# A change to a kernel

A Trainium2 kernel in Tile. Each change is traced through the code before it is run; then its result is given, and at the end why.

## The inputs

From the reference program:

~~~python
D_MODEL = 1024
BATCH = 1
SEQ = 512
DEPTH = 2
GRID_W = 64
CTX_LEN = 256
HEAD_DIM = 64
MIX_WIDTH = D_MODEL
NA_WIDTH = MIX_WIDTH // 4
NA_HEADS = NA_WIDTH // HEAD_DIM
NA_WIN_ROWS = 8
NA_WIN_COLS = 16
SSD_WIDTH = MIX_WIDTH // 2
SSD_HEADDIM = 64
SSD_HEADS = SSD_WIDTH // SSD_HEADDIM
SSD_GROUPS = 2
SSD_HEADS_PER_GROUP = SSD_HEADS // SSD_GROUPS
SSD_STATE = 128
SSD_CONV = 5
SSD_CHUNK = 128
SSD_CONV_CH = SSD_WIDTH + 2 * SSD_GROUPS * SSD_STATE
GQA_WIDTH = MIX_WIDTH - NA_WIDTH - SSD_WIDTH
GQA_Q_HEADS = GQA_WIDTH // HEAD_DIM
GQA_KV_HEADS = GQA_Q_HEADS // 2
GQA_REP = GQA_Q_HEADS // GQA_KV_HEADS
Q_BLOCK = 128
ROPE_THETA = 10000.0
ROPE_PAIRS = HEAD_DIM // 4
NA_IN = 3 * NA_WIDTH
SSD_IN = SSD_WIDTH + SSD_CONV_CH + 2 * SSD_HEADS
GQA_IN = GQA_WIDTH + 2 * GQA_KV_HEADS * HEAD_DIM
IN_WIDTH = NA_IN + SSD_IN + GQA_IN
FFN_HIDDEN = -(-(8 * D_MODEL) // (3 * 256)) * 256
EPS = 1e-6
kernel_name = 'hybrid_na_ssd_gqa_dit_block'
def setup_inputs(seed: int = 0) -> dict:
    key = jax.random.key(seed)
    ks = jax.random.split(key, 26)
    f32 = jnp.float32
    L = DEPTH
    def nrm(k, shape, scale):
        return jax.random.normal(k, shape, f32) * scale
    dt0 = jnp.exp(jax.random.uniform(ks[12], (L, 2, SSD_HEADS), f32, math.log(1e-3), math.log(1e-1)))
    return {
        'x': nrm(ks[0], (BATCH, SEQ, D_MODEL), 1.0),
        'c': nrm(ks[1], (BATCH, D_MODEL), 1.0),
        'ctx': nrm(ks[2], (BATCH, CTX_LEN, D_MODEL), 1.0),
        'c_ctx': nrm(ks[3], (D_MODEL,), 1.0),
        'mod_w': nrm(ks[4], (L, D_MODEL, 6 * D_MODEL), 0.5 * D_MODEL ** -0.5),
        'mod_b': nrm(ks[5], (L, 6 * D_MODEL), 0.01),
        'norm_attn_w': 1.0 + nrm(ks[6], (L, D_MODEL), 0.05),
        'norm_ffn_w': 1.0 + nrm(ks[7], (L, D_MODEL), 0.05),
        'w_in': nrm(ks[8], (L, D_MODEL, IN_WIDTH), D_MODEL ** -0.5),
        'na_rpb': nrm(ks[9], (L, NA_HEADS, 2 * NA_WIN_ROWS - 1, 2 * NA_WIN_COLS - 1), 0.1),
        'ssd_conv_w': nrm(ks[10], (L, SSD_CONV, SSD_CONV_CH), SSD_CONV ** -0.5),
        'ssd_conv_b': nrm(ks[11], (L, SSD_CONV_CH), 0.01),
        'ssd_dt_bias': dt0 + jnp.log(-jnp.expm1(-dt0)),
        'ssd_a_log': jnp.log(jax.random.uniform(ks[13], (L, 2, SSD_HEADS), f32, 1.0, 16.0)),
        'ssd_d': 1.0 + nrm(ks[14], (L, SSD_HEADS), 0.05),
        'ssd_norm_w': 1.0 + nrm(ks[15], (L, SSD_WIDTH), 0.05),
        'q_norm_w': 1.0 + nrm(ks[16], (L, HEAD_DIM), 0.05),
        'k_norm_w': 1.0 + nrm(ks[17], (L, HEAD_DIM), 0.05),
        'w_out': nrm(ks[18], (L, MIX_WIDTH, D_MODEL), MIX_WIDTH ** -0.5),
        'ffn_w_gate': nrm(ks[19], (L, D_MODEL, FFN_HIDDEN), D_MODEL ** -0.5),
        'ffn_w_up': nrm(ks[20], (L, D_MODEL, FFN_HIDDEN), D_MODEL ** -0.5),
        'ffn_w_down': nrm(ks[21], (L, FFN_HIDDEN, D_MODEL), FFN_HIDDEN ** -0.5),
        'final_norm_w': 1.0 + nrm(ks[22], (D_MODEL,), 0.05),
    }
def setup_inputs(seed=0):
    import zlib
    import numpy as np
    out = dict(_drawn_inputs(seed))
    spreads = {}
    factors = {'mod_b': 3.386,
     'na_rpb': 35.344,
     'ssd_conv_b': 8.0,
     'ssd_d': 5.556,
     'ssd_norm_w': 3.674,
     'q_norm_w': 8.0,
     'k_norm_w': 8.0,
     'norm_ffn_w': 2.699}
    for name, (base, spread) in spreads.items():
        noise = np.random.default_rng([zlib.crc32(name.encode()), seed]).standard_normal(out[name].shape)
        drawn = base * np.exp(spread * noise) if base else spread * noise
        out[name] = __import__('jax').numpy.asarray(drawn.astype(out[name].dtype))
    for name, factor in factors.items():
        out[name] = (out[name] * factor).astype(out[name].dtype)
    return out
~~~

## The kernel

This version passes the check below. Parts that the changes do not touch are left out, as marked.

~~~python
import math
from contextlib import ExitStack
import concourse.bass as bass
import concourse.tile as tile
from concourse import mybir
from concourse._compat import with_exitstack
F32 = mybir.dt.float32
F32R = mybir.dt.float32r
AF = mybir.ActivationFunctionType
ALU = mybir.AluOpType
AX = mybir.AxisListType
P = 128
D = 1024
KB = 8
NX = 512
NC = 256
NT = NX + NC
NHID = 22
EPS = 1e-6
L = 2
WK = [1, 0, 6, 7, 2, 3, 4, 5]
UCFG = [(0, 42, 0.5, 44, 22, 46, 47, 48), (0, 28, 0.5, 30, 0, 31, 32, 33)]
@with_exitstack
def hybrid_kernel(ctx: ExitStack, tc: tile.TileContext, a, out, dbg=None):
    nc = tc.nc
    dbg = dbg or {}
    cst = ctx.enter_context(tc.tile_pool(name="cst", bufs=1))
    sb = ctx.enter_context(tc.tile_pool(name="sb", bufs=1))
    ps = ctx.enter_context(tc.tile_pool(name="ps", bufs=1, space=bass.MemoryType.PSUM))
    dr = ctx.enter_context(tc.tile_pool(name="dr", bufs=1, space=bass.MemoryType.DRAM))
    uid = [0]
    def nm(s):
        uid[0] += 1
        return f"{s}_{uid[0]}"
    def T(pool, tag, bufs, shape, dt=F32):
        return pool.tile(shape, dt, tag=tag, bufs=bufs, name=nm(tag))
    XT = ["KA", "KA", "KB", "KB", "QN", "QN", "QN", "QN"]
    HT = ["HY"] * 4 + ["HS"] * 4 + ["HZ"] * 4 + ["PHA"] * 2 + ["PHB"] * 2
    GT = ["GV"] * 2 + ["GX"] * 4 + ["GB"] * 2 + ["GT"] * 2 + ["GC"] * 2 + ["GK", "GR", "GR", "GR"]
    BUFS = {t: (XT + HT + GT).count(t) for t in XT + HT + GT}
    BUFS.update(XFB=2, YO=1, HD=1)
    def slot(tag, dt=F32, shape=(P, NT)):
        return T(sb, tag, BUFS[tag], list(shape), dt)
    def ma(shape=(P, 776), dt=F32):
        return T(sb, "MA", 2, list(shape), dt)
    def mb(shape=(P, 776), dt=F32):
        return T(sb, "MB", 2, list(shape), dt)
    def mc(shape, dt=F32):
        return T(sb, "MC", 1, list(shape), dt)
    def sa(shape=(P, 256), dt=F32):
        return T(sb, "SA", 2, list(shape), dt)
    def sb_(shape=(P, 256), dt=F32):
        return T(sb, "SB", 2, list(shape), dt)
    def tiny(n):
        if n <= 16:
            return T(sb, "tiny", 14, [P, n])
        return T(sb, "tiny36", 5, [P, n]) if n <= 36 else T(sb, "tiny96", 4, [P, n])
    def ps_s():
        return T(ps, "S", 2, [P, 1024])
    def ps_t():
        return T(ps, "PT", 2, [P, 512])
    def ps_sm():
        return T(ps, "sm", 2, [P, 512])
    class Split:
        def __init__(self):
            self.t = [ps_t(), None]
        def __getitem__(self, idx):
            c0, c1 = idx[1].start, idx[1].stop
            if c0 < 512:
                return self.t[0][:, c0:c1]
            if self.t[1] is None:
                self.t[1] = ps_sm()
            return self.t[1][:, c0 - 512 : c1 - 512]
    class Gap:
        def __init__(self, t):
            self.t = t
        def __getitem__(self, idx):
            c0, c1 = idx[1].start, idx[1].stop
            o = 0 if c0 < 512 else 4
            return self.t[:, c0 + o : c1 + o]
    WB = {"wr": 2, "wh": 3, "wl": 3, "vh": 2, "vl": 2}
    V = nc.vector
    S = nc.scalar
    G = nc.gpsimd
    PE = nc.tensor
    POW = G
    c0 = cst.tile([P, 146], F32, name="c0", tag="c0")
# ... lines 88 to 91 left out
    ones = cst.tile([P, P], F32, name="ones", tag="ones")
    V.memset(ones, 1.0)
    mhalf = cst.tile([P, 64], F32, name="mhalf", tag="mhalf")
    V.memset(mhalf, -0.5)
    def load_consts():
        ncol = a["cpk1"].shape[1]
        c1 = cst.tile([P, ncol], F32, name="c1", tag="c1")
        nc.scalar.dma_start(c1, a["cpk1"])
        nrow = a["crow"].shape[1]
        c2 = cst.tile([P, nrow], F32, name="c2", tag="c2")
        nc.scalar.dma_start(c2, a["crow"].to_broadcast([P, nrow]))
        pos = [0, 0]
        def take(i, n):
            t = (c1, c2)[i][:, pos[i] : pos[i] + n]
            pos[i] += n
            return t
        r = {}
        for k in ("mod_b", "naw", "nfw", "convw", "convb", "ssdnw"):
            n = {"mod_b": 48, "naw": 8, "nfw": 8, "convw": 40, "convb": 8, "ssdnw": 4}[k]
            r[k] = [take(0, n) for _ in range(L)]
        r["masks"] = take(0, 4 * P)
        r["nam"] = take(0, 144)
        r["cosT"] = take(0, 256)
        r["sinT"] = take(0, 256)
        for k, n in (("dtb", 16), ("alog", 16), ("dsk", 8), ("qnw", 64), ("knw", 64)):
            r[k] = [take(1, n) for _ in range(L)]
        for l in range(L):
            V.tensor_scalar_mul(r["convw"][l], r["convw"][l], 0.5)
            V.tensor_scalar_mul(r["convb"][l], r["convb"][l], 0.5)
            V.tensor_scalar_mul(r["qnw"][l], r["qnw"][l], 0.125)
            S.activation(r["alog"][l], r["alog"][l], AF.Exp)
            V.tensor_scalar_mul(r["alog"][l], r["alog"][l], -1.0)
        return r
    cs = cst.tile([P, KB, 32], F32, name="cs", tag="cs")
    V.memset(cs, 0.0)
    sg0 = tiny(16)
    S.activation(sg0, cv, AF.Silu)
    V.tensor_copy(cs[:, :, 0:2], sg0.rearrange("p (k v) -> p k v", v=2))
    modT = [[None] * 12 for _ in range(L)]
    def mod_loads(l, c, tags):
        w, k = [], 0
        for tag in tags:
            if tag in ("wh", "wl"):
                wt, n = T(sb, tag, WB[tag], [P, 2, 512]), 2
            else:
                wt, n = T(sb, tag, BUFS[tag], [P, 1, 512]), 1
            src = a["mod_w"][k * P : (k + n) * P, c * 512 : (c + 1) * 512]
            nc.sync.dma_start(wt, src.rearrange("(k p) n -> p k n", p=P))
            w += [wt[:, i, :] for i in range(n)]
            k += n
        return w
    def mod_chunk(l, c, w):
        pm = ps_s()
        for k in range(KB):
            j = k % 4
            PE.matmul(
                pm[32 * j : 32 * j + 32, 0:512], lhsT=cs[:, k, :], rhs=w[k],
                start=(k < 4), stop=(k >= 4), tile_position=(0, 32 * j),
            )
        pt = pm[:, 0:8]
        ms = [sa() for _ in range(2)]
        for hf in range(2):
            V.tensor_copy(ms[hf], pm[:, hf * 256 : hf * 256 + 256])
        for i in range(4):
            o = (i % 2) * P
            PE.matmul(pt[:, 2 * i : 2 * i + 2], lhsT=ms[i // 2][:, o : o + P], rhs=sel, start=True, stop=True)
        m = cst.tile([P, 4, 2], F32, name=f"mod{l}_{c}", tag=f"mod{l}_{c}")
        V.tensor_tensor(
            m, pt.rearrange("p (s v) -> p s v", v=2),
            mod_b[l][:, 4 * c : 4 * c + 4].unsqueeze(2).to_broadcast([P, 4, 2]), ALU.add,
        )
        modT[l][c] = m
    def mod_rows():
        r = []
        for i, tag in enumerate(("XFB", "XFB", "YO", "HD")):
            t = T(sb, tag, BUFS[tag], [P, 512])
            x = (ma, mb)[i % 2]([P, 512])
            nc.sync.dma_start(x, a["cvec"][:, i * 512 : i * 512 + 512].to_broadcast([P, 512]))
            S.activation(t, x, AF.Tanh, scale=0.5)
            V.scalar_tensor_tensor(t, t, 1.0, x, ALU.add, ALU.mult)
            S.activation(t, t, AF.Copy, scale=0.5)
            r.append(t)
        return r
    def mod_dots(l, c, rows, ptile, aside):
        acc = tiny(16)
        for b in range(4):
            src = a["mod_wT"][l, 4 * c + b]
            if not aside:
                w = T(sb, "wr", 2, [P, 1024])
                nc.sync.dma_start(w, src)
            for hf in range(2):
                hs_ = slice(hf * 512, hf * 512 + 512)
                if aside:
                    wv = slot("QN")[:, 0:512]
                    nc.sync.dma_start(wv, src[:, hs_])
                else:
                    wv = w[:, hs_]
                for v in range(2):
                    o = 8 * hf + 2 * b + v
                    x, p_ = rows[2 * v + hf], ptile() if v == 0 else wv
                    if aside:
                        G.tensor_tensor(out=p_, in0=wv, in1=x, op=ALU.mult)
                        S.activation(p_, p_, AF.Copy, accum_out=acc[:, o : o + 1])
                    else:
                        V.tensor_tensor_reduce(
                            out=p_, in0=wv, in1=x, scale=1.0, scalar=0.0, op0=ALU.mult, op1=ALU.add,
                            accum_out=acc[:, o : o + 1],
                        )
            if b < 3:
                yield
        V.tensor_tensor(acc[:, 0:8], acc[:, 0:8], acc[:, 8:16], ALU.add)
        m = cst.tile([P, 4, 2], F32, name=f"mod{l}_{c}", tag=f"mod{l}_{c}")
        V.tensor_tensor(
            m, acc[:, 0:8].rearrange("p (s v) -> p s v", v=2),
            mod_b[l][:, 4 * c : 4 * c + 4].unsqueeze(2).to_broadcast([P, 4, 2]), ALU.add,
        )
        modT[l][c] = m
        yield
    def mod_ap(l, which, d, v):
        return modT[l][which * 2 + d // 4][:, d % 4, v : v + 1]
    def scale_tiles(l, which, nw):
        res = []
        for i in range(2):
            c = which * 2 + i
            t = cst.tile([P, 4, 2], F32, name=f"sc{l}_{c}", tag=f"sc{l}_{c}")
            V.scalar_tensor_tensor(
                t, modT[l][c], 1.0, nw[:, 4 * i : 4 * i + 4].unsqueeze(2).to_broadcast([P, 4, 2]),
                ALU.add, ALU.mult,
            )
            res.append(t)
        return res
    def rsqrt_small(ssq, n, inv):
        v = tiny(n)
        V.tensor_scalar(out=v, in0=ssq, scalar1=inv, scalar2=EPS, op0=ALU.mult, op1=ALU.add)
        return rsqrt(v, n)
    def rsqrt(v, n):
        y = tiny(n)
        POW.tensor_tensor(out=y, in0=v, in1=mhalf[:, 0:n], op=ALU.pow)
        t = tiny(n)
        V.scalar_tensor_tensor(t, y, -0.5, y, ALU.mult, ALU.mult)
        V.tensor_tensor(t, t, v, ALU.mult)
        r = tiny(n)
        V.scalar_tensor_tensor(r, t, 1.5, y, ALU.add, ALU.mult)
        return r
    def parts(ntok):
        return [(0, 0, NX)] + ([(1, NX, NT)] if ntok > NX else [])
    def split(hi, lo, src, scale=None):
        if scale is None:
            S.activation(hi, src, AF.Copy)
            V.tensor_tensor(lo, src, hi.bitcast(F32), ALU.subtract)
        else:
            S.activation(hi, src, AF.Copy, scale=scale)
            V.scalar_tensor_tensor(lo, src, scale, hi.bitcast(F32), ALU.mult, ALU.subtract)
    def h_tiles():
        return [slot(HT[d], F32R) for d in range(KB)], [slot(HT[8 + d], F32R) for d in range(KB)]
    def spread(rstd, n):
        pb = ps_sm()
        for tb in range(n // P):
            PE.matmul(
                pb[:, tb * P : (tb + 1) * P], lhsT=rstd[:, tb : tb + 1].to_broadcast([P, P]),
                rhs=ident, start=True, stop=True,
            )
        pbs = T(sb, "pr", 3, [P, NX])[:, 0:n]
        S.activation(pbs, pb[:, 0:n], AF.Copy)
        return pbs
    def make_h(l, xT, h, pbs, part, shi, sc):
        v, c0, c1 = part
        n = c1 - c0
        for d in range(KB):
            aside = d in (2, 4, 6)
            t1 = (mb if aside else ma)([P, NX])[:, 0:n]
            hi, lo = h[0][d][:, c0:c1], h[1][d][:, c0:c1]
            s_ = sc[d // 4][:, d % 4, v : v + 1]
# ... lines 265 to 272 left out
    def load_w(src, n, to="w"):
        raw = T(sb, "wr", 2, [P, n])
        nc.sync.dma_start(raw, src)
        hi, lo = (T(sb, to + p_, WB[to + p_], [P, n], F32R) for p_ in "hl")
        S.activation(hi, raw, AF.Copy)
        V.tensor_tensor(lo, raw, hi.bitcast(F32), ALU.subtract)
        return hi, lo
    def proj_ws(pt, wh, wl, xh, xl, nk, segs, ks=None):
        order = ks or list(range(nk))
        for k in order:
            w0 = wh[:, k * P : (k + 1) * P]
            w1 = wl[:, k * P : (k + 1) * P]
            for i, (w, xx) in enumerate(((w0, xh[k]), (w0, xl[k]), (w1, xh[k]))):
                for c0, c1 in segs:
                    ins = PE.matmul(
                        pt[:, c0:c1], lhsT=w, rhs=xx[:, c0:c1],
                        start=(k == (0 if len(order) == 1 else order[0]) and i == 0),
                        stop=(k == (nk - 1 if len(order) == 1 else order[-1]) and i == 2),
                    )
        return ins.ins
    def proj_as(pt, ws, n, kper, xh, xl, t):
        for k in range(KB):
            wh, wl = ws[k // kper]
            o = (k % kper) * n
            h0, l0 = (z[k][:, t * P : (t + 1) * P] for z in (xh, xl))
            for i, (s, w) in enumerate(((h0, wh), (h0, wl), (l0, wh))):
                PE.matmul(
                    pt[:, 0:n], lhsT=s, rhs=w[:, o : o + n],
                    start=(k == 0 and i == 0), stop=(k == KB - 1 and i == 2),
                )
    def load_half(dst, src, r0, half, n):
        nc.sync.dma_start(dst[64 * half : 64 * half + 64, 0:n].bitcast(F32), src[r0 : r0 + 64, 0:n])
    def prep_q(src, r0, n):
        Q = slot("QN", F32R)
        for i in range(2):
            load_half(Q, src[i], r0, i, n)
        return Q
    def prep_k(src, r0):
        r = []
        for i in range(2):
            K = slot("KA" if i == 0 else "KB", F32R)
            for hf in range(2):
                load_half(K, src[i], r0, hf, NT)
            r.append(K)
        return r
    def attn(V2, xk, kts, qcols, bias, yout):
# ... lines 319 to 323 left out
        def scores(qk, j, qi):
# ... lines 325 to 327 left out
            for i, K in enumerate((K1, K2)):
# ... lines 329 to 332 left out
                PE.matmul(st[:, 512:768], lhsT=Q[:, q0 : q0 + P], rhs=K[:, 512:768], start=(i == 0), stop=(i == 1))
            m = ms[j, qi] = tiny(8)
            if bias is not None:
                if j not in t2:
                    t2[j] = bias(j)
                V.tensor_tensor_reduce(
# ... lines 339 to 350 left out
        def normalise(j, qi):
            m, p_ = ms[j, qi], pr[j, qi]
            V.reciprocal(m[:, 4:5], m[:, 3:4])
            G.tensor_scalar(out=p_, in0=p_, scalar1=m[:, 4:5], scalar2=1.0, op0=ALU.mult, op1=ALU.mult)
        def transposes(j, qi):
            t_ = ph[j, qi] = slot("PH" + "AB"[j], F32, (P, 6, P))
            for i in range(ng):
                n = min(3, nkt - 3 * i)
                pt = ps_t()
                for k in range(n):
                    kk = 3 * i + k
# ... lines 362 to 368 left out
        def values(qi):
            pv = ps_sm()
            for k in range(nkt):
                for j in range(2):
                    PE.matmul(
                        pv[64 * j : 64 * j + 64, 0:P], lhsT=V2(kts[k], j), rhs=ph[j, qi][:, k, :],
                        start=(k == 0), stop=(k == nkt - 1), tile_position=(0, 64 * j),
                    )
            yout(pv, qi)
        return [
            (lambda qk, j=j, qi=qi: scores(qk, j, qi), lambda j=j, qi=qi: normalise(j, qi),
             lambda j=j, qi=qi: transposes(j, qi), (lambda qi=qi: values(qi)) if j else None, j,
             (lambda j=j: t2.update({j: bias(j)})) if bias is not None and qi == 0 else None)
            for j in range(2) for qi in range(2)
        ]
    xT = [slot(t) for t in XT]
    ssq0 = tiny(12)
    def load_tok(tb):
        src = a["x"][tb * P : (tb + 1) * P, :] if tb < 4 else a["ctx"][(tb - 4) * P : (tb - 3) * P, :]
        for hf in range(2):
            pt = (ps_t if hf == 0 else ps_sm)()
            xin = (ma if hf == 0 else mb)([P, 512])
            nc.sync.dma_start(xin, src[:, hf * 512 : hf * 512 + 512])
            for i in range(4):
# ... lines 393 to 403 left out
    C = load_consts()
    mod_b, naw, nfw = C["mod_b"], C["naw"], C["nfw"]
    convb, ssdnw = C["convb"], C["ssdnw"]
    convw = [t.rearrange("p (b j) -> p b j", j=5) for t in C["convw"]]
    dtb, alog, dsk, qnw, knw = (C[k] for k in ("dtb", "alog", "dsk", "qnw", "knw"))
    mU, mL, mSL, mSU = (C["masks"][:, i * P : (i + 1) * P] for i in range(4))
    nam = C["nam"].rearrange("p (i c) -> p i c", i=3)
    cosT = C["cosT"].rearrange("p (t c) -> p t c", t=4)
    sinT = C["sinT"].rearrange("p (t c) -> p t c", t=4)
    mod_chunk(0, 0, mw[0])
    mod_chunk(0, 2, mw[1])
    for tb in range(4, 6):
        load_tok(tb)
    mw = [mod_loads(0, 1, ["wh", "wl", "XFB", "XFB", "YO", "HD"]), mod_loads(0, 3, HT[4:8] + HT[12:16])]
    ssq1 = tiny(6)
    rstd = []
    for c0, c1 in ((0, 4), (4, 6)):
        V.tensor_tensor(ssq1[:, c0:c1], ssq0[:, c0:c1], ssq0[:, 6 + c0 : 6 + c1], ALU.add)
        rstd.append(spread(rsqrt_small(ssq1[:, c0:c1], c1 - c0, 1.0 / D), (c1 - c0) * P))
    mod_chunk(0, 1, mw[0])
    mod_chunk(0, 3, mw[1])
    for l in range(L):
        last = l == L - 1
        ntok = NX if last else NT
        xsegs = [(0, NX)]
        asegs = [(0, NX), (NX, NT)]
        osegs = xsegs if last else asegs
        ntt = ntok // P
        xcp = [(0, 0, NX), (1, NX, NT)]
        tparts = [(0, 0, 256), (0, 256, NX)] if last else xcp
        sc1 = scale_tiles(l, 1, naw[l])
        hh, hl = h_tiles()
        for r_, part in zip(rstd, xcp):
            make_h(l, xT, (hh, hl), r_, part, 0, sc1)
        xsp = []
        def wblk(i):
            return load_w(a["w_blk"][l, i].rearrange("p k c -> p (k c)"), 1024)
        def spill(pt, n, name, scale, perm):
            if perm:
                hi, lo = ma([P, NT], F32R), mb([P, NT], F32R)
            else:
                hi, lo = (T(sb, "pr", 3, [P, NT], F32R) for _ in range(2))
            for c0, c1 in [(0, 512)] + ([(512, n)] if n > 512 else []):
                sv, hv, lv = pt[:, c0:c1], hi[:, c0:c1], lo[:, c0:c1]
                if perm and c0 == 0:
                    sv = sv.rearrange("p (r c) -> p c r", c=64)
                    hv, lv = (z.rearrange("p (c r) -> p c r", r=8) for z in (hv, lv))
                if scale == 1.0:
                    split(hv, lv, sv)
                else:
                    split(hv, lv, sv, scale)
            r = []
            for t in (hi, lo):
                d = dr.tile([P, NT], F32, name=nm(name), tag=nm(name))
                nc.scalar.dma_start(d[:, 0:n], t[:, 0:n].bitcast(F32))
                r.append(d)
            return r
        ws = [wblk(i) for i in range(2)]
        pts = [ps_s(), Split()]
        for seg in osegs:
            for k in range(KB):
                for w, pt in zip(ws, pts):
                    proj_ws(pt, w[0], w[1], hh, hl, KB, [seg], [k])
        for d in range(KB):
            t = dr.tile([P, NT], F32, name=nm("xsp"), tag=f"xsp{l}_{d}")
            nc.sync.dma_start(t[:, 0:ntok], xT[d][:, 0:ntok])
            xsp.append(t)
        nqk = [spill(pts[i], ntok, "nq", 0.125, True) for i in range(2)]
        md = iter(())
        if not last:
            rows = mod_rows()
            md = (
                0
                for c in range(4, 10)
                for _ in mod_dots(
                    0, c, rows, lambda: slot("KA")[:, 0:512], True
                )
            )
        step_md = lambda n: [next(md, None) for _ in range(n)]
        for i in range(2, 4):
            step_md(4)
            w = wblk(i)
            pt = ps_s()
            proj_ws(pt, w[0], w[1], hh, hl, KB, asegs)
            nqk.append(spill(pt, NT, "nk", 1.0, True))
        wv = [wblk(4 + b) for b in range(2)]
        wkv = []
        for i in range(3):
            k0, k1 = 3 * i, min(3 * i + 3, 8)
            src = a["w_kvdt"][l, :, k0:k1, :].rearrange("p k c -> p (k c)")
            wkv.append(load_w(src, (k1 - k0) * 272, "w" if i == 2 else "v"))
        Vn = []
        for b in range(2):
            step_md(4)
            w = wv[b]
            pt = ps_s()
            proj_ws(pt, w[0], w[1], hh, hl, KB, asegs)
            t = mb([P, NT])
            S.activation(
                t[:, 0:512].rearrange("p (c r) -> p c r", r=8), pt[:, 0:512].rearrange("p (r c) -> p c r", c=64),
                AF.Copy,
            )
            S.activation(t[:, 512:768], pt[:, 512:768], AF.Copy)
            vt = slot("GV", F32, (P, 6, P))
            for i in range(2):
                pt = ps_t()
                for k in range(3):
                    PE.transpose(pt[:, k * P : (k + 1) * P], t[:, (3 * i + k) * P : (3 * i + k + 1) * P], ident)
                V.tensor_copy(vt[:, 3 * i : 3 * i + 3, :], pt[:, 0:384].rearrange("p (t c) -> p t c", c=P))
            Vn.append(vt)
        ydr = [dr.tile([P, NT], F32, name=nm("ydr"), tag=nm("ydr")) for _ in range(4)]
        nhalf = 2 if last else 3
        def na_bias(h, half):
            t2 = slot("GR", F32, (P, 2, 48, 8))
            rp = a["rpb"][l, h]
            for i in range(2):
                r0 = 32 - 16 * (half + i)
                nc.sync.dma_start(t2[:, i], rp[:, r0 : r0 + 48, :])
            G.tensor_tensor(
                out=t2, in0=t2, in1=nam[:, half : half + 2].unsqueeze(3).to_broadcast([P, 2, 48, 8]), op=ALU.add
            )
            return [t2[:, i].rearrange("p c r -> p (c r)") for i in range(2)]
        def na_sets():
            for b in range(2):
                def prep(b=b):
                    return [(prep_q(nqk[b], 64 * j, ntok), *prep_k(nqk[2 + b], 64 * j)) for j in range(2)]
                def vsel(kt, j, b=b):
                    return Vn[b][:, kt, 64 * j : 64 * j + 64]
                units = []
                for half in range(nhalf):
                    yt = []
                    def yout(pv, qi, b=b, half=half, yt=yt):
                        if qi == 0:
                            yt.append(sb_())
                        yv = yt[0]
                        if half < 2:
                            yv = yv.rearrange("p (r c) -> p r c", r=8)
                            ov = yv.rearrange("p r c -> p c r")[:, 16 * qi : 16 * qi + 16, :]
                            S.activation(ov, pv[:, 0:P].rearrange("p (c r) -> p c r", r=8), AF.Copy)
                            ydst = ydr[b][:, 0:512].rearrange("p (r c) -> p r c", c=64)[:, :, 32 * half : 32 * half + 32]
                        else:
                            S.activation(yv[:, qi * P : qi * P + P], pv[:, 0:P], AF.Copy)
                            ydst = ydr[b][:, 512:768]
                        if qi == 1:
# ... lines 548 to 559 left out
        raws = [slot("GR", F32, (P, 6, P)) for _ in range(3)]
        ssr = tiny(36)
        if last:
            V.memset(ssr, 1.0)
        gqk = [None] * 3
        def head_in(pt, i, t):
            S.activation(raws[i][:, t, :], pt, AF.Copy)
            sq = sa([P, P])
            S.activation(sq, pt, AF.Square)
            o = 12 * i + 2 * t
            V.tensor_reduce(
                out=ssr[:, o : o + 2], in_=sq.rearrange("p (h c) -> p h c", c=64), op=ALU.add, axis=AX.X
            )
# ... lines 573 to 604 left out
        def head_tr(i, n):
            pt = Split()
            for t in range(n // P):
                PE.transpose(pt[:, t * P : (t + 1) * P], raws[i][:, t, :], ident)
            gqk[i] = spill(pt, n, "gq", 1.0, False)
        def p_kv():
            for t in range(6):
                pt = ps_sm() if t % 2 else ps_t()
                proj_as(pt, wkv, 272, 3, hh, hl, t)
                V.tensor_copy(Vg[:, t, :], pt[:, 128:256])
                V.tensor_tensor(dtr[:, t, :], pt[:, 256:272], dtb[l], ALU.add)
                head_in(pt[:, 0:P], 0, t)
                step_md(1)
        def p_q():
            wq = [load_w(a["w_q"][l, i].rearrange("p k c -> p (k c)"), 1024) for i in range(2)]
            for t in range(ntt):
                pt = ps_sm() if t % 2 else ps_t()
                proj_as(pt, wq, 256, 4, hh, hl, t)
                for i in range(2):
                    head_in(pt[:, i * P : (i + 1) * P], 1 + i, t)
                step_md(1)
        def gqa_sets():
            for g in range(2):
                def prep(g=g):
                    kk = prep_k(gqk[0], 64 * g)
                    return [(prep_q(gqk[1 + g], 64 * j, ntok), *kk) for j in range(2)]
                def vsel(kt, j, g=g):
                    return Vg[:, kt, 64 * g : 64 * g + 64]
                units = []
                for half in range(nhalf):
                    def yout(pv, qi, g=g, half=half):
                        k = 6 + g
                        if yh[k] is None:
                            yh[k], yl[k] = (mb([P, NT], F32R) if g else slot("GV", F32R) for _ in range(2))
                        o = 256 * half + P * qi
                        split(yh[k][:, o : o + P], yl[k][:, o : o + P], pv[:, 0:P])
# ... lines 641 to 647 left out
        def p_xbc(b):
            conly = last and b >= 6
            w = wblk(6 + b)
            pt = Gap(ps_s())
            proj_ws(pt, w[0], w[1], hh, hl, KB, xsegs if conly else asegs)
            pt = pt.t
            wid = 512 if conly else 772
            if not conly:
                V.memset(pt[:, 512:516], 0.0)
            ac = mb()
            S.activation(
                ac[:, 0:wid], pt[:, 0:wid], AF.Identity, scale=convw[l][:, b, 2:3], bias=convb[l][:, b : b + 1]
# ... lines 660 to 669 left out
            V.scalar_tensor_tensor(o[:, 0:512], th[:, 0:512], 1.0, ac[:, 0:512], ALU.add, ALU.mult)
            if not conly:
                V.scalar_tensor_tensor(o[:, 512:768], th[:, 516:772], 1.0, ac[:, 516:772], ALU.add, ALU.mult)
            if b >= 4:
                (BT, CT)[b // 6][b % 2] = o
            xb[b] = o
        def p_xtr(b):
            o = xb[b]
            if b < 6:
                if b >= 4:
                    Bs[b - 4] = slot("GB", F32, (P, 6, P))
                for i in range(2):
                    pt = ps_t()
                    for k in range(3):
                        t = 3 * i + k
# ... lines 685 to 691 left out
        zsp = [dr.tile([P, 6, 256], F32, name=nm("zsp"), tag=nm("zsp")) for _ in range(2)]
        def p_z(g):
            wz = [load_w(a["w_z"][l, g, i].rearrange("p k c -> p (k c)"), 1024, "w" if last and g else "v") for i in range(2)]
            for t in range(ntt):
                yield
                pt = ps_sm() if t % 2 else ps_t()
                proj_as(pt, wz, 256, 4, hh, hl, t)
                th = T(sb, "zt", 2, [P, 256])
                S.activation(th, pt[:, 0:256], AF.Tanh, scale=0.5)
                V.scalar_tensor_tensor(th, th, 1.0, pt[:, 0:256], ALU.add, ALU.mult)
                nc.scalar.dma_start(zsp[g][:, t, :], th)
            yield
        def decays():
            dtv = T(sb, "dtv", 1, [P, 6, 16])
            dA = T(sb, "dA", 1, [P, 6, 16])
            fl = lambda t: t.rearrange("p c h -> p (c h)")
            tmp = tiny(96)
            e1 = tiny(96)
            s1 = tiny(96)
            s2 = tiny(96)
            V.tensor_scalar_mul(tmp, fl(dtr), -1.0)
            V.tensor_tensor(tmp, fl(dtr), tmp, ALU.min)
# ... lines 714 to 728 left out
            EX = T(sb, "EX", 1, [P, 5, 6, 16])
            S.activation(EX.rearrange("p a c h -> p (a c h)"), pd[:, 0:480], AF.Exp)
            ncum = T(sb, "dtr", 1, [P, 6, 16])
            crow = []
            pc = ps_t()
            for i, m in enumerate((mU, mL)):
                PE.matmul(pc[0:96, i * P : (i + 1) * P], lhsT=fl(dA), rhs=m, start=True, stop=True)
            cT = sa()
            S.activation(cT[0:96, :], pc[0:96, 0:256], AF.Copy)
            for i in range(2):
# ... lines 739 to 742 left out
                t = dr.tile([1, 96 * P], F32, name=nm("crow"), tag=nm("crow"))
# ... lines 744 to 754 left out
        for b in range(8):
            p_xbc(b)
            step_md(3)
            if not last:
                for _ in range((1, 2, 2, 1, 1, 2, 2, 0)[b]):
                    next(zs[b // 4])
# ... lines 761 to 770 left out
        def hb(ap, w):
            return ap.unsqueeze(2).to_broadcast([P, ap.shape[1], w])
# ... lines 773 to 775 left out
        def ysl(g, c):
            return y[g][c // 3][:, c % 3, :]
        def xsl(g, c):
            return xs[g][c // 3][:, c % 3, :].rearrange("p (h q) -> p h q", q=64)
        def diag(c, g):
# ... lines 781 to 801 left out
            V.tensor_tensor(gl, pg, mL, ALU.mult)
            xfb = ma([P, 2, 4, 64])
            for i in range(2):
                G.tensor_tensor(
# ... lines 806 to 812 left out
            for h in range(4):
                o = py[:, h * 64 : h * 64 + 64]
                PE.matmul(o, lhsT=E[:, h, :], rhs=xfb[:, 0, h, :], start=True, stop=False)
                PE.matmul(o, lhsT=Wb[:, h, :], rhs=xfb[:, 1, h, :], start=False, stop=True)
            ydst = ysl(g, c)
            V.tensor_tensor(ydst, py, ydst, ALU.add)
        def skip(c):
            for g in range(2):
                G.tensor_tensor(
                    out=ysl(g, c).rearrange("p (h q) -> p h q", q=64), in0=xsl(g, c),
                    in1=hb(dsk[l][:, 4 * g : 4 * g + 4], 64), op=ALU.mult,
                )
        fo = [4, 5, 0, 1, 2, 3]
        bo = [5, 4, 3, 2, 1, 0]
        def steps():
            hs = [None, None]
            seq = [(i, dd) for i in range(6) for dd in range(2)]
            def weigh(i, dd):
                if i == 5:
                    return None
                c = (fo, bo)[dd][i]
                xe = T(sb, "XFB", 2, [P, 8, 64])
                for g in range(2):
                    G.tensor_tensor(
                        out=xe[:, 4 * g : 4 * g + 4, :], in0=xsl(g, c),
                        in1=hb(tdt[:, c, 8 * dd + 4 * g : 8 * dd + 4 * g + 4], 64), op=ALU.mult,
                    )
                return xe
            for i, dd in seq:
# ... lines 842 to 845 left out
                if i < 5:
                    if i > 0:
# ... lines 848 to 850 left out
                        )
                    pst = ps_t()
                    for g in range(2):
                        PE.matmul(
# ... lines 855 to 862 left out
                yield
                if i > 0 and c in ych:
                    py = ps_t()
                    for g in range(2):
                        PE.matmul(
# ... lines 868 to 878 left out
        def load_z():
            with tc.issue_after(rows_in[-1]):
                for g in range(2):
                    for i in range((ntt + 2) // 3):
                        n = min(3, ntt - 3 * i)
                        t = slot("HZ").rearrange("p (t c) -> p t c", c=256)
                        nc.sync.dma_start(t[:, 0:n, :], zsp[g][:, 3 * i : 3 * i + n, :])
                        zt.append(t)
        YT = ["GX"] * 4 + ["GB"] * 2 + ["GT"] * 2
        def gate(c0, c1):
            nz = (ntt + 2) // 3
            ssy = tiny(4)
            for i, c in enumerate((c0, c1)):
                for g in range(2):
# ... lines 893 to 895 left out
                    S.activation(sq, yy, AF.Square, accum_out=ssy[:, 2 * g + i : 2 * g + i + 1])
            ss2 = tiny(2)
            V.tensor_tensor(ss2, ssy[:, 0:2], ssy[:, 2:4], ALU.add)
            ry = rsqrt_small(ss2, 2, 1.0 / 512)
# ... lines 900 to 902 left out
        def y_out(b):
            k = 2 + b
            yh[k], yl[k] = (slot(t, F32R) for t in YT[2 * b : 2 * b + 2])
            for t0 in range(0, ntt, 3):
                n = min(3, ntt - t0)
                pt = ps_t()
                for t in range(n):
                    PE.transpose(
                        pt[:, t * P : (t + 1) * P], ysl(b // 2, t0 + t)[:, (b % 2) * P : (b % 2) * P + P], ident
                    )
                cc = slice(t0 * P, (t0 + n) * P)
                split(yh[k][:, cc], yl[k][:, cc], pt[:, 0 : n * P], ssdnw[l][:, b : b + 1])
        def y_in(b):
            src = ma([P, NT])
            nc.sync.dma_start(src[:, 0:ntok], ydr[b][:, 0:ntok])
            yh[b] = slot("GR", F32R)
            yl[b] = slot("GR", F32R) if b else mc([P, NT], F32R)
            split(yh[b][:, 0:ntok], yl[b][:, 0:ntok], src[:, 0:ntok])
# ... lines 921 to 925 left out
        def scores(i):
            if i >= nu:
                return
            si, prep, u = units[i]
            if si not in preps:
                preps[si] = prep()
                if si == 3:
# ... lines 933 to 936 left out
            u[0](lambda: preps[si][u[4]])
            if i + 2 < nu and units[i + 2][2][5]:
                units[i + 2][2][5]()
        def spread_over(n, u0, u1):
            return [u0 + (u1 - u0) * i / n for i in range(n)]
        for _ in md:
            pass
        xT = []
        dA = [0, 2, 4, 5, 1, 3, 6, 7]
        dch = ([4, 5] if not last else []) + [0, 3, 1, 2]
        dgs = [diag(c, g) for c in dch for g in range(2)]
        nd = len(dgs)
        st_ = steps()
        def tick(t):
            if t % 3 == 1 and t // 3 + 1 < nd:
                next(dgs[t // 3 + 1])
            for k in range(t // 3, t // 3 - 2, -1):
                if 0 <= k < nd and 0 < t - 3 * k < 6:
                    next(dgs[k], None)
        U = UCFG[l]
        ev = [(u, 0, lambda t=t: tick(t)) for t, u in enumerate(spread_over(3 * nd + 3, U[0], U[1]))]
        ev += [(u, 1, lambda: next(st_, None)) for u in spread_over(36, U[2], U[3])]
        if not last:
            ev.append((U[4], 2, lambda: gate(4, 5)))
        ev.append((6, 2, load_z))
# ... lines 962 to 967 left out
        def events(u):
            while ev and ev[0][0] <= u:
                ev.pop(0)[2]()
        next(dgs[0])
        if last:
            next(zs[1])
        else:
            scores(0)
        for n, _ in enumerate(z for g in zs for z in g):
            if last and n == 5:
                scores(0)
            if n == (6 if last else 0):
                scores(1)
                units[0][2][1]()
# ... lines 982 to 991 left out
            events(i + 0.5)
            if pend:
                pend()
            pend = units[i][2][3]
        pend()
        acc = None
        def residual(d, pt, which, prts, sqacc):
            nonlocal acc
            for v, c0, c1 in prts:
                V.scalar_tensor_tensor(
                    xT[d][:, c0:c1], pt[:, c0:c1], mod_ap(l, which, d, v), xT[d][:, c0:c1], ALU.mult, ALU.add
                )
            if not sqacc:
                return None
            c0, c1 = prts[0][1], prts[-1][2]
            if d == 0:
                acc = mc([P, NT])
                sq = acc[:, c0:c1]
            else:
                sq = mb([P, NT])[:, c0:c1]
            S.activation(sq, xT[d][:, c0:c1], AF.Square)
            if 0 < d < KB - 1:
                V.tensor_tensor(acc[:, c0:c1], acc[:, c0:c1], sq, ALU.add)
            return sq
        def token_sums(src, n):
            pq = ps_sm()
            for tb in range(n):
                ins = PE.matmul(
                    pq[:, tb : tb + 1], lhsT=src[:, tb * P : (tb + 1) * P], rhs=ones[:, 0:1], start=True, stop=True
                )
            return pq[:, 0:n], ins.ins
        fin = False
        def tail_blocks(load, nk, xh, xl, which, order, then):
            d0, d1 = KB - 2, KB - 1
            ws = [load(d) for d in (d0, d1)]
            pts = [ps_s() for _ in ws]
            rs = []
            ins = None
            def block(i, part):
                c = [part[1:]]
                last_ = proj_ws(pts[i], ws[i][0], ws[i][1], xh, xl, nk, c, order)
                return last_, residual(d0 + i, pts[i], which, [part], True)
            def sums(part, sq):
                _, c0, c1 = part
                n = (c1 - c0) // P
                qa, _ = token_sums(acc[:, c0:c1], n)
                qs, ins = token_sums(sq, n)
                va, v = tiny(n), tiny(n)
                V.tensor_scalar(out=va, in0=qa, scalar1=1.0 / D, scalar2=EPS, op0=ALU.mult, op1=ALU.add)
                V.scalar_tensor_tensor(v, qs, 1.0 / D, va, ALU.mult, ALU.add)
                return rsqrt(v, n), ins
            def row(part, r_):
                rs.append(r_ if fin and last else spread(r_, part[2] - part[1]))
            block(0, tparts[0])
            _, sq = block(1, tparts[0])
            for p0, p1 in zip(tparts, tparts[1:]):
                block(0, p1)
                r_, ins = sums(p0, sq)
                with tc.issue_after(ins):
                    ins, sq = block(1, p1)
                with tc.issue_after(ins):
                    row(p0, r_)
            r_, _ = sums(tparts[-1], sq)
            row(tparts[-1], r_)
            for part, r_ in zip(tparts, rs):
                then(part, r_)
        def load_wo(d, i=1):
            return load_w(a["w_out"][l, d, :, 4 * i : 4 * i + 4].rearrange("p k c -> p (k c)"), 512)
        for i, d in enumerate(dA):
            events(nu + i)
            w = load_wo(d, 0)
            pt = ps_s()
            proj_ws(pt, w[0], w[1], [yh[k] for k in WK[0:4]], [yl[k] for k in WK[0:4]], 4, osegs)
            residual(d, pt, 2, parts(ntok), False)
            events(nu + i + 0.5)
        events(1e9)
        ysh, ysl_ = [yh[k] for k in WK[4:8]], [yl[k] for k in WK[4:8]]
        for d in range(KB - 2):
            w = load_wo(d)
            pt = ps_s()
            proj_ws(pt, w[0], w[1], ysh, ysl_, 4, osegs)
            residual(d, pt, 2, parts(ntok), True)
        sc2 = scale_tiles(l, 4, nfw[l])
        hs2 = []
        def norm2(part, r_):
            if not hs2:
                hs2.extend(h_tiles())
            make_h(l, xT, hs2, r_, part, 3, sc2)
        tail_blocks(load_wo, 4, ysh, ysl_, 2, None, norm2)
        hh, hl = hs2
        def load_gu(name, j):
            return load_w(a[name][l, j].rearrange("p k c -> p (k c)"), 1024)
        def final(part, r_):
            if part[1] == 0:
                for i in range(2):
                    fw.append(slot(HT[i])[:, 0:512])
                    nc.scalar.dma_start(fw[i], a["fnw"][:, i * 512 : i * 512 + 512].to_broadcast([P, 512]))
            for t in range(part[1] // P, part[2] // P):
                tt = t - part[1] // P
                for i in range(2):
                    pt = ps_t()
                    for d in range(4):
                        PE.transpose(pt[:, d * P : (d + 1) * P], xT[4 * i + d][:, t * P : (t + 1) * P], ident)
                    o = (ma if i == 0 else mb)([P, 512])
                    V.scalar_tensor_tensor(o, pt, r_[:, tt : tt + 1], fw[i], ALU.mult, ALU.mult)
                    nc.sync.dma_start(out[t * P : (t + 1) * P, i * 512 : i * 512 + 512], o)
        fw = []
        md = iter(())
        if not last:
            rows = mod_rows()
            md = (
                0
                for z in [(0, 10), (0, 11)] + [(1, c) for c in range(12)]
                for _ in mod_dots(*z, rows, ps_t, False)
            )
        j0 = 0
        groups = [8, 7, 7]
        for gi, ng in enumerate(groups):
            gh, gl_ = [], []
            for j in range(j0, j0 + ng):
                if j == 0:
                    ws = [load_gu(n, 0) for n in ("w_gate", "w_up")]
                    pg, pu = ps_s(), Split()
                    for part in tparts:
                        for k in range(KB):
                            for w, pt in zip(ws, (pg, pu)):
                                proj_ws(pt, w[0], w[1], hh, hl, KB, [part[1:]], [k])
                else:
                    w = load_gu("w_gate", j)
                    pg = ps_s()
                    proj_ws(pg, w[0], w[1], hh, hl, KB, osegs)
                step_md(int(j > 1))
                sg = ma([P, NT])
                S.activation(sg[:, 0:ntok], pg[:, 0:ntok], AF.Silu)
                if j > 0:
                    w = load_gu("w_up", j)
                    pu = ps_s()
                    proj_ws(pu, w[0], w[1], hh, hl, KB, osegs)
                gg = mb([P, NT])
                for c0, c1 in osegs if j == 0 else [(0, ntok)]:
                    V.tensor_tensor(gg[:, c0:c1], pu[:, c0:c1], sg[:, c0:c1], ALU.mult)
                hi = slot(GT[2 * (j - j0)], F32R)
                lo = slot(GT[2 * (j - j0) + 1], F32R)
                split(hi[:, 0:ntok], lo[:, 0:ntok], gg[:, 0:ntok])
                gh.append(hi)
                gl_.append(lo)
                step_md(j % 2 if j > 1 else 0)
            fin = gi == len(groups) - 1
            def load_dn(d):
                return load_w(a["w_down"][l, d, :, j0 : j0 + ng, :].rearrange("p k c -> p (k c)"), ng * P)
            for d in range(KB - 2 if fin else KB):
                w = load_dn(d)
                pt = ps_s()
                proj_ws(pt, w[0], w[1], gh, gl_, ng, osegs)
                residual(d, pt, 5, parts(ntok), fin)
                step_md(1)
            for _ in md if fin else ():
                pass
            if fin:
                rstd = []
                tail_blocks(load_dn, ng, gh, gl_, 5, None, final if last else lambda p_, r_: rstd.append(r_))
            j0 += ng
def _layout(inp):
    import numpy as np
    g = {k: np.ascontiguousarray(np.asarray(v)) for k, v in inp.items()}
    f = np.float32
    c = np.ascontiguousarray
    r = {}
    r["x"] = g["x"][0]
    r["ctx"] = g["ctx"][0]
    r["mod_w"] = c(g["mod_w"][0, :, 0:2048])
    r["mod_wT"] = c(g["mod_w"].transpose(0, 2, 1)).reshape(2, 48, 128, 1024)
    r["cvec"] = c(np.concatenate([g["c"][0], g["c_ctx"]])[None])
    chan = lambda v, n: c(v.reshape(2, n, 128).transpose(0, 2, 1))
    wi = g["w_in"]
    cols = [wi[:, :, 128 * i : 128 * i + 128] for i in range(6)]
    cols += [wi[:, :, 1280 + 128 * i : 1408 + 128 * i] for i in range(8)]
    r["w_blk"] = c(np.stack(cols, 1).reshape(2, 14, 8, 128, 128).transpose(0, 1, 3, 2, 4))
    def act(w):
        n = w.shape[-1]
        return w.reshape(2, 2, 4, 128, n).transpose(0, 1, 3, 2, 4)
# ... lines 1173 to 1213 left out
    r["cpk1"] = c(np.concatenate(per, 1))
    rows = [g["ssd_dt_bias"].reshape(2, 16), g["ssd_a_log"].reshape(2, 16), g["ssd_d"], g["q_norm_w"], g["k_norm_w"]]
    r["crow"] = c(np.concatenate([v.reshape(-1) for v in rows])[None])
    return r
def kernel(**inputs):
    import concourse.bacc as _bacc
    from concourse.bass_utils import run_bass_kernel_spmd as _run
    arrs = _layout(inputs)
    nc = _bacc.Bacc("TRN2", target_bir_lowering=False, num_devices=1, dynamic_dma_scratch_size=1024)
    arrays, aps = {}, {}
    for k, v in arrs.items():
        arrays[f"in_{k}_dram"] = v
        aps[k] = nc.dram_tensor(f"in_{k}_dram", v.shape, mybir.dt.from_np(v.dtype), kind="ExternalInput").ap()
    o = nc.dram_tensor("out_0_dram", (512, 1024), F32, kind="ExternalOutput").ap()
# ... lines 1228 to 1232 left out
~~~

## The check

Each version is built for the chip and then run in the instruction-level simulator with its race detector on. The run must end, and the outputs must be finite and agree with the reference within bounds. A version can fail by a data race, a semaphore race, a deadlock, NaN or inf, wrong values, a read of memory that it has not written, or a refusal by the build. The simulator fills memory that was never written with NaN and refuses most reads of bytes that still belong to an earlier tile. Tile gives a tile its slot at its first write; tiles of one tag take their slots in the order in which the code first writes them, while other ready work may be reordered; a deadlock over slots is found when the kernel is built.

## Change 1, to the kernel above

~~~diff
--- before.py
+++ after.py
@@ -474,7 +474,7 @@
             rows = mod_rows()
             md = (
                 0
-                for c in range(4, 10)
+                for c in range(4, 8)
                 for _ in mod_dots(
                     0, c, rows, lambda: slot("KA")[:, 0:512], True
                 )
@@ -1059,10 +1059,14 @@
             return load_w(a["w_out"][l, d, :, 4 * i : 4 * i + 4].rearrange("p k c -> p (k c)"), 512)
         for i, d in enumerate(dA):
             events(nu + i)
+            if not last and i == 0:
+                rows = mod_rows()
+                md = (0 for c in (8, 9) for _ in mod_dots(0, c, rows, ps_t, False))
             w = load_wo(d, 0)
             pt = ps_s()
             proj_ws(pt, w[0], w[1], [yh[k] for k in WK[0:4]], [yl[k] for k in WK[0:4]], 4, osegs)
             residual(d, pt, 2, parts(ntok), False)
+            step_md(int(i > 1))
             events(nu + i + 0.5)
         events(1e9)
         ysh, ysl_ = [yh[k] for k in WK[4:8]], [yl[k] for k in WK[4:8]]
@@ -1071,6 +1075,9 @@
             pt = ps_s()
             proj_ws(pt, w[0], w[1], ysh, ysl_, 4, osegs)
             residual(d, pt, 2, parts(ntok), True)
+            step_md(1)
+        for _ in md:
+            pass
         sc2 = scale_tiles(l, 4, nfw[l])
         hs2 = []
         def norm2(part, r_):
@@ -1098,7 +1105,6 @@
         fw = []
         md = iter(())
         if not last:
-            rows = mod_rows()
             md = (
                 0
                 for z in [(0, 10), (0, 11)] + [(1, c) for c in range(12)]
~~~

### Trace

1. The diff, hunk by hunk.
 - First `md`: `range(4, 10)` becomes `range(4, 8)`, so the GpSimd form covers chunks 4 to 7 of layer 0 only.
 - `dA` loop: at `i == 0` of layer 0, `rows = mod_rows()` (tags XFB, YO, HD, MA, MB) and a new `md` over chunks 8 and 9 in the non-aside form (tags `wr`, PT, tiny). `step_md(int(i > 1))` runs after each residual.
 - Second `w_out` loop: `step_md(1)` per trip, then a drain before `scale_tiles(l, 4, ...)`.
 - FFN: the later `rows = mod_rows()` is removed, and the rows from the `dA` loop are reused.

2. Are chunks 8 and 9 produced before use? `mod_dots` yields four times per chunk: three under `if b < 3` and one at the end. Two chunks give 8 items. Steps at i = 2..7 give 6 and the next loop's first two trips give 2, so all 8 are consumed, and `for _ in md: pass` covers any remainder. `scale_tiles(l, 4, ...)` reads `modT[l][8]` and `modT[l][9]` after that. Chunks 4 and 5, read by `residual(..., 2, ...)`, remain in the first generator. This closes. For `last`, `md` is `iter(())` from the top of the layer or an exhausted generator, so the new steps do nothing.

3. Does `step_md` see the new `md`? It is a lambda over the function's variable `md`, looked up at each call, and the loop rebinds that same variable. The `md` expression's `rows` is bound too, and `rows` is not rebound before the FFN. This closes.

4. Are operands legal? `V.tensor_tensor_reduce` writes `ptile()` in PSUM as fp32 with both inputs in SBUF. The Trainium skill's PSUM page permits a VectorE PSUM write in a 4-byte dtype. The `v == 1` output goes in place to `wv`. This closes.

5. XFB, YO and HD: `weigh` uses XFB in `steps`, whose ticks run from 0.5 to 44 for layer 0. The unit loop comes earlier in code, so those writes precede the rows. Uses of YO and HD in `steps` are left out, so nothing is concluded from them.

6. MA and MB inside `mod_rows`: `x = (ma, mb)[i % 2]([P, 512])`, so rows 1 and 3 each need an MB slot. MB has 2 slots. Who holds them at `i == 0`? In `gqa_sets`, `yh[k], yl[k] = (mb([P, NT], F32R) if g else slot("GV", F32R) ...)` with `k = 6 + g`. For g = 1, `yh[7]` and `yl[7]` occupy both MB slots, written by `split` during the units, all before the last `pend()`.

7. When are those two released? `WK = [1, 0, 6, 7, 2, 3, 4, 5]`, so `WK[0:4]` holds 7, and the `dA` loop reads `yh[7]`, `yl[7]` in `proj_ws` at every i from 0 to 7. Release needs the matmuls of i = 7. The second loop uses `WK[4:8]` and does not touch them. So the DMA into row 1's `x` cannot start until the i = 7 matmuls are done.

8. Is that only a delay? It is if nothing up to i = 7 needs row 1. Run the `wr` tag, 2 slots:
 - i = 0, 1: `load_w` takes a `wr` tile and frees it after the two splitting operations.
 - i = 2: `load_w` as before; then `step_md(1)` runs b = 0 of chunk 8: `w = T(sb, "wr", 2, [P, 1024])`, DMA, and reduces with `rows[2 * v + hf]`. For hf = 1, v = 0 the operand is `rows[1]`, so this `wr` tile stays held.
 - i = 3: `load_w` uses the other slot and frees it; then b = 1 takes it and also waits for `rows[1]`. Both `wr` slots are held.
 - i = 4: `raw = T(sb, "wr", 2, [P, n])` has no slot. Its matmuls cannot run, nor those of i = 5, 6, 7.

9. Can reordering break this? Tiles of one tag are first written in code order, so the raw tile of i = 4 cannot pass the two `mod_dots` tiles, and row 1's `x` cannot pass `yh[7]` and `yl[7]` in MB. The cycle is: `wr` tiles wait for `rows[1]`; `rows[1]` waits for MB; MB waits for the i = 7 matmuls; those wait for `wr`. It closes on every schedule.

10. The remaining place, the removed FFN call: the rows keep their contents, because `mod_dots` writes only `p_`, `acc` and `m`. The old call stood after `tail_blocks`, when `yh[7]` and `yl[7]` had had their last reads, so MB was free there.

11. One certain fault was found: a slot cycle over MB and `wr` in layer 0, met while the build schedules, before any value is computed. The forecast is a deadlock found at build.

Verdict before the run: it deadlocks (chance of passing: 3 in 100).

### Result

The version deadlocked.

~~~text
DeadlockException: Deadlock detected!
Tile MB_1009_4839 (needed by I-4840, InstDMACopy from kernel.py::169) is waiting for a slot of tag 'MB' of pool 'sb' (bufs=2); all of that tag's slots are held by MB_934_4550, MB_935_4551.
Tile wr_1049_5047 (needed by I-5048, InstDMACopy from kernel.py::275) is waiting for a slot of tag 'wr' of pool 'sb' (bufs=2); all of that tag's slots are held by wr_1035_4984, wr_1046_5039.
If the tiles on a line above must be live at the same time, raise bufs= for their tag or give some of them another tag.
  line 1234, in kernel: with tile.TileContext(nc, schedule_with_timeline_sim=True) as tc:
~~~

## Trying a fix

Steps 6 to 9 found it. MB_1009 is the staging tile of row 1, behind MB_934 and MB_935, `yh[7]` and `yl[7]`; wr_1049 is the raw weight of i = 4, behind wr_1035 and wr_1046 of `mod_dots`. Staging every row in MA removes the edge to MB.

~~~diff
--- before.py
+++ after.py
@@ -166,5 +166,5 @@
         for i, tag in enumerate(("XFB", "XFB", "YO", "HD")):
             t = T(sb, tag, BUFS[tag], [P, 512])
-            x = (ma, mb)[i % 2]([P, 512])
+            x = ma([P, 512])
             nc.sync.dma_start(x, a["cvec"][:, i * 512 : i * 512 + 512].to_broadcast([P, 512]))
             S.activation(t, x, AF.Tanh, scale=0.5)
~~~

Each `x` in MA is freed by its own row's second operation, and the message names no MA tile as waiting. All rows can then be filled before i = 2, so `wr` keeps turning over. No space is added. The risk is a left-out `gate` or event line that needs XFB, YO or HD after the rows take them, a cycle that the first one could hide; the printed schedule makes this unlikely. Chance of passing: 83 in 100.

The patched version passed the check.

The run confirms that no cycle is left and that the values agree with the reference; the patched version was not run on a chip. The patch cures the fault and keeps every part of the change. The four inputs of `mod_rows` now share the two MA slots, at the first call in layer 0 too, where the fault did not require it. No other printed place needs mending.

## Why change 1 failed

The deciding rule is in the check as stated: tiles of one tag are first written in the order in which the code writes them, so a `load_w` cannot pass the `mod_dots` tiles before it. The kernel before the change was protected by calling `mod_rows()` in the FFN, after the last read of `yh[7]` and `yl[7]`.

On a chip. The build stops while the instructions are being ordered, so no program exists and nothing reaches a chip.

The trace in hindsight. The forecast was right, and by the true cause. Steps 6 to 9 decided it and hold, apart from one clause of step 6 on timing; the build stop settles the question that step 8 opened with, whether it was only a delay. Step 10 is false where it says that `mod_dots` "writes only `p_`, `acc` and `m`": `nc.sync.dma_start(w, src)` also writes the `wr` tile `w`. Its conclusion stands, since none of these is a row. Step 6 is inexact where it puts the writes of `yh[7]` and `yl[7]` "all before the last `pend()`": `pend = units[i][2][3]` makes that call run the last unit's `values`, so if that unit is of g = 1 the last `split` is inside it. The slots are taken at the first writes, so nothing else changes. Step 5 left the uses of YO and HD in `steps` open. The message names neither tag, and the patched version, which still puts the rows there, passed.

To carry over. When a producer is moved earlier into a loop, check whether its temporaries share a tag with tiles that the whole loop keeps live, and whether its stalled consumers hold slots that the loop's own later loads need.
